# A change to a kernel

A Trainium2 kernel in raw Bass for eight cores. Each change is traced through the code before it is run; then its result is given, and at the end why.

## The inputs

From the reference program:

~~~python
D_MODEL = 1024
BATCH = 1
SEQ = 512
DEPTH = 2
ATT_HEADS = 8
ATT_KV_HEADS = 2
HEAD_DIM = 64
WINDOW = 128
ROT_DIM = HEAD_DIM // 4
ROPE_THETA = 500000.0
SGU_GROUPS = 8
SGU_GROUP_DIM = 64
CHUNK = 128
CONV_WIDTH = 3
CONV_DIM = D_MODEL
D_FF = 2816
PLE_DIM = 256
N_EVEN = (DEPTH + 1) // 2
N_ODD = DEPTH // 2
ALPHA = (2 * DEPTH) ** 0.25
BETA = (8 * DEPTH) ** -0.25
LN_EPS = 1e-5
Q_W = ATT_HEADS * HEAD_DIM
KV_W = ATT_KV_HEADS * HEAD_DIM
SGU_W = SGU_GROUPS * SGU_GROUP_DIM
AB_IN = Q_W + 2 * KV_W + 2 * SGU_W
AB_OUT = Q_W + SGU_W
kernel_name = "hybrid_gmlp_swa_shortconv_deepnorm"
_drawn_inputs = setup_inputs
def setup_inputs(seed: int = 0) -> dict:
    key = jax.random.key(seed)
    ks = jax.random.split(key, 24)
    nrm = jax.random.normal
    f32 = jnp.float32
    x = nrm(ks[0], (BATCH, SEQ, D_MODEL), f32)
    p = nrm(ks[1], (DEPTH, BATCH, SEQ, PLE_DIM), f32)
    offset = jax.random.randint(ks[2], (BATCH, 1), 0, 4096, dtype=jnp.int32)
    positions = offset + jnp.arange(SEQ, dtype=jnp.int32)[None, :]
    ln_g = 1.0 + 0.02 * nrm(ks[3], (DEPTH, 3, D_MODEL), f32)
    ln_b = 0.02 * nrm(ks[4], (DEPTH, 3, D_MODEL), f32)
    ffn_w_gate = nrm(ks[5], (DEPTH, 2, D_MODEL, D_FF), f32) * D_MODEL ** -0.5
    ffn_w_up = nrm(ks[6], (DEPTH, 2, D_MODEL, D_FF), f32) * D_MODEL ** -0.5
    ffn_w_down = nrm(ks[7], (DEPTH, 2, D_FF, D_MODEL), f32) * (D_FF ** -0.5 * BETA)
    ab_w_in = nrm(ks[8], (N_EVEN, D_MODEL, AB_IN), f32) * D_MODEL ** -0.5
    ab_sinks = nrm(ks[9], (N_EVEN, ATT_HEADS), f32)
    sgu_ln_g = 1.0 + 0.02 * nrm(ks[10], (N_EVEN, SGU_W), f32)
    sgu_ln_b = 0.02 * nrm(ks[11], (N_EVEN, SGU_W), f32)
    sgu_w_s = nrm(ks[12], (N_EVEN, SGU_GROUPS, CHUNK, CHUNK), f32) * CHUNK ** -0.5
    sgu_b_s = 1.0 + 0.1 * nrm(ks[13], (N_EVEN, SGU_GROUPS, CHUNK), f32)
    ab_w_out = nrm(ks[14], (N_EVEN, AB_OUT, D_MODEL), f32) * (AB_OUT ** -0.5 * BETA)
    sc_w_in = nrm(ks[15], (N_ODD, D_MODEL, 3 * CONV_DIM), f32) * D_MODEL ** -0.5
    sc_conv_w = nrm(ks[16], (N_ODD, CONV_WIDTH, CONV_DIM), f32) * CONV_WIDTH ** -0.5
    sc_w_out = nrm(ks[17], (N_ODD, CONV_DIM, D_MODEL), f32) * (CONV_DIM ** -0.5 * BETA)
    ple_w_proj = nrm(ks[18], (DEPTH, PLE_DIM, D_MODEL), f32) * PLE_DIM ** -0.5
    ple_w_gate = nrm(ks[19], (DEPTH, D_MODEL, D_MODEL), f32) * D_MODEL ** -0.5
    return {"x": x, "p": p, "positions": positions, "ln_g": ln_g, "ln_b": ln_b,
            "ffn_w_gate": ffn_w_gate, "ffn_w_up": ffn_w_up, "ffn_w_down": ffn_w_down,
            "ab_w_in": ab_w_in, "ab_sinks": ab_sinks, "sgu_ln_g": sgu_ln_g, "sgu_ln_b": sgu_ln_b,
            "sgu_w_s": sgu_w_s, "sgu_b_s": sgu_b_s, "ab_w_out": ab_w_out,
            "sc_w_in": sc_w_in, "sc_conv_w": sc_conv_w, "sc_w_out": sc_w_out,
            "ple_w_proj": ple_w_proj, "ple_w_gate": ple_w_gate}
def setup_inputs(seed=0):
    import zlib
    import numpy as np
    out = dict(_drawn_inputs(seed))
    spreads = {}
    factors = {'ab_sinks': 8.0, 'sgu_ln_g': 8.0, 'sgu_ln_b': 8.0, 'sgu_b_s': 3.789}
    for name, (base, spread) in spreads.items():
        noise = np.random.default_rng([zlib.crc32(name.encode()), seed]).standard_normal(out[name].shape)
        drawn = base * np.exp(spread * noise) if base else spread * noise
        out[name] = __import__('jax').numpy.asarray(drawn.astype(out[name].dtype))
    for name, factor in factors.items():
        out[name] = (out[name] * factor).astype(out[name].dtype)
    return out
~~~

## The kernel

This version passes the check below. Parts that the changes do not touch are left out, as marked.

~~~python
from contextlib import ExitStack
import concourse.bass as bass
import numpy as np
from concourse import mybir
F32 = mybir.dt.float32
F32R = mybir.dt.float32r
I32 = mybir.dt.int32
ALU = mybir.AluOpType
ACT = mybir.ActivationFunctionType
AX = mybir.AxisListType
P = 128
CORES = 8
SEQ = 512
OWN = SEQ // CORES
HALO = 2
MAIN = OWN + HALO
# ... lines 17 to 23 left out
PER = DT // QUADS
DEPTH = 2
D_FF = 2816
FT = D_FF // P
FJOBS = FT // 2
# ... lines 29 to 47 left out
def plan_slabs():
    first, n = {}, 0
    for layer in range(DEPTH):
        for half in range(2):
            for name, count in (("up", 2 * FJOBS), ("down", FT // 2)):
                first[name, layer, half] = n
                n += count
            if half == 0:
                stages = ((("q", 2), ("su", 1), ("kv", 1), ("sv", 2), ("su_rest", 1), ("mix_out", 4)) if layer == 0
                          else (("conv_in", 12), ("mix_out", 4)))
# ... lines 58 to 66 left out
    slot, after, load = [], [], []
    for n in range(n_slabs):
        at, s = min(free)
        free.remove((at, s))
        load.append(slot.count(s) + 1)
        slot.append(s)
        after.append(at)
        free.append((n + 1, s))
    return slot, after, load
def split_two_pi():
    c1 = float(np.floor(TWO_PI * 2.0 ** 9) / 2.0 ** 9)
    rest = TWO_PI - c1
    scale = 2.0 ** (11 - np.floor(np.log2(rest)))
    c2 = float(np.floor(rest * scale) / scale)
    return c1, c2, float(TWO_PI - c1 - c2)
def build_program(nc, weights, xT, pT, positions, ln_gb, sinks, sgu_gb, sgu_wT, sgu_b, conv_w,
                  consts, att_mask, sgu_mask, starts, outT):
    FIRST, N_SLABS = plan_slabs()
    GROWN_AT = FIRST["down", 0, 0] + FT // 2
    LATE_AT = FIRST["mix_out", 0] + 1
# ... lines 87 to 93 stand in the diff
    PARTS = [sum(m <= n for m in SPLIT) for n in range(N_SLABS)]
    def ring(n):
        return (PARTS[n] - 1) % RING
    def ahead(n):
        return SPLIT[min(PARTS[n] + RING, len(SPLIT)) - 1]
    ctx = ExitStack()
    with ctx:
        def sb(name, shape, dt=F32):
            return ctx.enter_context(nc.sbuf_tensor(name, shape, dt))
        def sem(name):
            return ctx.enter_context(nc.semaphore(name))
        w_hi = sb("w_hi", [P, RING, SLAB], F32R)
        w_lo, raw = [], []
        def padded(size):
            return (size + 31) // 32 * 32
        def add_slot(at):
            w_lo.append(nc.alloc_sbuf_tensor_at(f"w_lo{len(w_lo)}", [P, SLAB], F32R, offset=at))
            raw.append(nc.alloc_sbuf_tensor_at(f"raw{len(raw)}", [P, SLAB], F32, offset=at))
        def place(name, size):
# ... lines 113 to 122 left out
        first_size, main_size = padded(4 * FT * WIN), padded(4 * FT * MAIN)
        at = place("inner_space", max(2 * first_size, 2 * main_size + 4 * GROWN * SLAB) // 4)
        first_o = nc.alloc_sbuf_tensor_at("first_o", [P, FT, 2, WIN], F32R, offset=at)
        first_o_hi, first_o_lo = first_o[:, :, 0, :], first_o[:, :, 1, :]
        o_hi, o_lo = (nc.alloc_sbuf_tensor_at(f"o_{part}", [P, FT, MAIN], F32R, offset=at + i * main_size)
                      for i, part in enumerate(("hi", "lo")))
        o_pack = nc.alloc_sbuf_tensor_at("o_pack", [P, FT, 2 * OWN], F32R, offset=at)
        pack_hi, pack_lo = o_pack[:, :, 0:OWN], o_pack[:, :, OWN:2 * OWN]
# ... lines 131 to 145 left out
        for by_group in (normed, stats6, stats2, dev, shift):
            by_group["O"] = by_group["L"] = by_group["M"]
# ... lines 148 to 190 left out
        czT = sb("czT", [P, DT, HALO + MAIN])
        conv_y, conv_t = spatial["E"], spatial["M"]
        last_inner = conv_y[:, 0:2, 0:OWN]
        ple_s, ple_t = conv_c, conv_cz
        bank = [ctx.enter_context(nc.psum_tensor(f"bank{b}", [P, 512], F32)) for b in range(8)]
        loaded = [sem(f"loaded{s}") for s in range(RAW + GROWN + LATE)]
        hi_ready, lo_ready, slab_used = sem("hi_ready"), sem("lo_ready"), sem("slab_used")
# ... lines 198 to 218 left out
        low_summed, low_copied = sem("low_summed"), sem("low_copied")
# ... lines 220 to 224 left out
        for by_group in (xT_ready, x_hi_ready, x_lo_ready, var_ready, std_ready, shift_ready, normed_ready, x_turned):
            by_group["O"] = by_group["L"] = by_group["M"]
# ... lines 227 to 239 left out
        b_ready, b_turned, conv_ready, conv_hi, conv_lo = (sem(n) for n in ("b_ready", "b_turned", "conv_ready",
                                                                           "conv_hi", "conv_lo"))
# ... lines 242 to 245 left out
        TOK = {"E": EARLY, "M": MAIN, "L": MAIN, "O": OWN}
        AT = {"E": 0, "M": EARLY, "L": 0, "O": HALO}
# ... lines 248 to 250 left out
        FIRST_DOWN_BANKS, DOWN_BANKS = {"E": (4, 5), "M": (6, 7)}, {"M": (1, 3), "L": (1, 3), "O": (3, 5)}
        FIRST_X_BANKS, X_BANKS = {"E": (0, 0, 1), "M": (2, 1, 3)}, {"M": (7, 6, 2), "L": (7, 6, 2), "O": (7, 1, 2)}
        ADDED_BANKS = (7, 2)
        OUT_BANKS = ((3, 5), (3, 4))
        PLE_BANKS, GATE_BANKS = ((4, 5), (6, 4)), ((0, 6), (0, 1))
        ROWS_BANK, ROWS_AT = 3, HALF - GROUPS
        PLE_GROUP = ("L", "O")
# ... lines 258 to 261 left out
        def last_slab_of(d):
            return FIRST["down", 0, 0] + (FT * (d + 1) - 1) // BLOCKS
# ... lines 264 to 287 left out
        def x_high(k, g):
            return late_pack[:, k, 0:OWN] if g == "O" else cols(x_hi, k, g)
        def x_low(k, g):
            return late_pack[:, k, OWN:2 * OWN] if g == "O" else cols(x_lo, k, g)
# ... lines 292 to 302 left out
        def inner_places(layer, half, j):
            k = slice(2 * j, 2 * j + 2)
            if (layer, half) == PACKED_FFN:
                src = tiles(PACKED_TURN_BANK[j % 2], 2, MAIN)
                return pack_hi[:, k, :], pack_lo[:, k, :], src[:, :, HALO:MAIN]
# ... lines 308 to 311 left out
        def _(sp):
# ... lines 313 to 330 left out
            for h in range(QUADS):
                sp.wait_ge(xT_ready["M"][h], HALF_STEPS[h] * X_OF["ple", 1])
                sp.dma_start(outT[:, h * PER:(h + 1) * PER, :],
                             late_x[:, h * PER:(h + 1) * PER, HALO:MAIN]).then_inc(out_stored, 16)
# ... lines 335 to 354 left out
        def _(act):
            done, warmed = [0], [0]
            def split_to(last):
                for n in range(done[0], min(last + 1, N_SLABS)):
                    done[0] = n + 1
                    if n in DIRECT:
                        continue
                    act.wait_ge(loaded[SLOT[n]], 16 * SLOT_LOAD[n])
                    if PARTS[n] > RING:
                        act.wait_ge(slab_used, SPLIT[PARTS[n] - 1 - RING] + 1)
                    nc.scalar.activation(w_hi[:, ring(n), :], raw[SLOT[n]][:, :], ACT.Copy).then_inc(hi_ready, 1)
# ... lines 366 to 371 left out
            for h in range(QUADS):
                k = slice(h * PER, (h + 1) * PER)
                nc.scalar.activation(x_hi[:, k, :], x[:, k, :], ACT.Copy).then_inc(first_hi, 1)
            act.wait_ge(loaded[0], 16)
            for h in range(QUADS):
                for i in (2 * h, 2 * h + 1):
                    c = slice(i * PIECE, (i + 1) * PIECE)
# ... lines 379 to 381 left out
            for half, signal in enumerate((second_hi, hi_ready)):
                c = slice(half * SLAB // 2, (half + 1) * SLAB // 2)
# ... lines 384 to 397 left out
            def first_ffn():
# ... lines 399 to 402 left out
                for f in range(FT):
# ... lines 404 to 418 left out
                inner_high(FT - 1)
# ... lines 420 to 427 left out
            def ffn(layer, half):
                n0, count = FIRST["up", layer, half], FJOBS * (2 * layer + half - 1)
# ... lines 430 to 443 left out
                split_to(FIRST["down", layer, half] + 4)
                inner_high(FJOBS - 1)
                split_to(FIRST["down", layer, half] + 8)
                warm(ACT.Sqrt)
            def packed_ffn(layer, half):
                n0, count = FIRST["up", layer, half], FJOBS * (2 * layer + half - 1)
# ... lines 450 to 462 left out
                for h in range(QUADS):
                    act.wait_ge(slab_used, FIRST["ple_proj", 1] + 1)
# ... lines 465 to 475 left out
                split_to(FIRST["down", layer, half] + 4)
                inner_high(FJOBS - 1)
                split_to(FIRST["down", layer, half] + 8)
# ... lines 479 to 481 left out
                nc.scalar.activation(dev[g][0:TOK[g], 0:1], stats2[g][0:TOK[g], 1:2], ACT.Sqrt,
                                     bias=eps[0:TOK[g], 1:2]).then_inc(std_ready[g], 1)
            def normalise(g, i, h, banks):
                n = TOK[g]
                act.wait_ge(shift_ready[g], i + 1)
                nc.scalar.activation(normed[g][0:n, h * HALF:(h + 1) * HALF], sums(g, banks, h), ACT.Identity,
                                     scale=dev[g][0:n, 1:2], bias=shift[g][0:n, :]).then_inc(normed_ready[g][h], 1)
            def refresh(g, i, h, r, banks):
                act.wait_ge(x_turned[g], h + 1 if g == "E" else 3 * i + 3)
                for k in range(PER):
                    d = h * PER + k
                    ins = nc.scalar.activation(cols(x, d, g), x_tile(banks[g], d, TOK[g]), ACT.Identity,
                                               scale=gb[:, 0, i, d:d + 1], bias=gb[:, 1, i, d:d + 1])
                ins.then_inc(xT_ready[g][h], 1)
                act.wait_ge(xT_ready[g][h], r)
                nc.scalar.activation(x_high(slice(h * PER, (h + 1) * PER), g), quad(x, h, g), ACT.Copy).then_inc(x_hi_ready[g][h], 1)
            def norm(layer, which, last, banks, next_func):
                i, r = 3 * layer + which, X_OF[layer, which]
                g = "O" if (layer, which) in PACKED else "M" if (layer, which) == (0, 0) else "L"
                split_to(last + (3 if g == "L" else 2 if which < 2 else 1))
                if g == "O":
                    low_last = last - (2 if which == 1 else 1)
                    for h, (signal, count) in enumerate(((low_summed, which), (slab_used, low_last + 1))):
                        act.wait_ge(signal, count)
                        nc.scalar.activation(low_rows[:, h, :], bank[banks[g][h]][:, :], ACT.Copy).then_inc(low_copied, 1)
                    split_to(last + (4 if which == 1 else 2))
                deviation(g, i)
                normalise(g, i, 1, banks)
                if g == "O":
                    split_to(last + 2)
                refresh(g, i, 1, r, x_banks(layer, which))
                if next_func is not None:
                    split_to(last + (4 if which == 1 or layer == 0 else 3))
                    warm(next_func)
                if (layer, which) == (0, 0):
                    split_to(last + 3)
                    deviation("E", i)
                    act.wait_ge(spatial_ready, 2)
                    for h in range(QUADS):
                        normalise("E", i, h, banks)
                    split_to(last + 4)
                    for h in range(QUADS):
                        refresh("E", i, h, r, x_banks(layer, which))
            def attention_mixer():
                kv, sv_first, su_rest, out = (FIRST[n, 0] for n in ("kv", "sv", "su_rest", "mix_out"))
                act.wait_ge(setup_ready, 5)
                for i, g in enumerate("ME"):
                    split_to(sv_first + i)
                    act.wait_ge(*((main_kv_done, 1) if g == "M" else (slab_used, kv + 1)))
                    for head in range(KV):
                        c = slice(head * HEAD_DIM, (head + 1) * HEAD_DIM)
# ... lines 533 to 539 left out
                for head in range(KV):
                    rows = slice(head * HEAD_DIM, (head + 1) * HEAD_DIM)
# ... lines 542 to 574 left out
                                         bias=shift[g][0:n, :]).then_inc(v_scaled, 1)
                scale_v(0, "E")
                scale_v(1, "M")
                act.wait_ge(pv_done, 1)
                nc.scalar.activation(att_whole, tiles(PV_BANK, 2, MAIN, 2 * MAIN), ACT.Copy).then_inc(att_ready, 1)
                nc.scalar.activation(o_hi[:, 0:2, :], tiles(PV_BANK, 2, MAIN), ACT.Copy).then_inc(attT_hi, 1)
                split_to(out + 2)
                act.wait_ge(sgu_turned, 1)
                nc.scalar.activation(inner_quad(o_hi, 1), tiles(SGUT_BANK, PER, MAIN), ACT.Copy).then_inc(sguT_hi, 1)
                split_to(out + 3)
            def conv_mixer():
                n0, out = FIRST["conv_in", 1], FIRST["mix_out", 1]
                def copy_out(dst, h, b, last, signal):
                    act.wait_ge(slab_used, last + 1)
                    nc.scalar.activation(dst[0:MAIN, h * HALF:(h + 1) * HALF], bank[b][0:MAIN, :],
                                         ACT.Copy).then_inc(signal, 1)
                def turned_product(h):
                    act.wait_ge(cz_turned, h + 1)
                    nc.scalar.activation(czT[:, h * PER:(h + 1) * PER, HALO:HALO + MAIN], tiles((7, 2)[h], PER, MAIN),
# ... lines 594 to 600 stand in the diff
                split_to(n0 + 7)
                copy_out(conv_c, 1, 3, n0 + 5, c_ready)
                turned_product(0)
                split_to(n0 + 11)
                turned_product(1)
                copy_out(conv_b, 0, 5, n0 + 9, b_ready)
                split_to(out + 1)
# ... lines 608 to 613 stand in the diff
                for h in range(QUADS):
                    split_to(n0 + 2 * h + 3)
                    act.wait_ge(slab_used, n0 + 2 * h + 2)
                    if packed:
                        nc.scalar.activation(low_rows[:, h, :], bank[GATE_BANKS[layer][h]][:, :], ACT.Copy).then_inc(gate_copied, 1)
                        act.wait_ge(gate_whole, h + 1)
                    nc.scalar.activation(ple_s[0:n, h * HALF:(h + 1) * HALF], bank[GATE_BANKS[layer][h]][0:n, :],
                                         ACT.Sigmoid).then_inc(sig_ready, 1)
                if layer < DEPTH - 1:
                    split_to(n0 + 6)
                    warm(ACT.Silu)
            for layer in range(DEPTH):
                ffn(layer, 0) if layer else first_ffn()
                norm(layer, 0, FIRST["down", layer, 0] + FT // 2 - 1, down_banks(layer, 0),
                     None)
                attention_mixer() if layer == 0 else conv_mixer()
                norm(layer, 1, FIRST["mix_out", layer] + 3, {g: OUT_BANKS[layer] for g in "LO"}, ACT.Silu)
                packed_ffn(layer, 1) if (layer, 1) == PACKED_FFN else ffn(layer, 1)
                norm(layer, 2, FIRST["down", layer, 1] + FT // 2 - 1, DOWN_BANKS, ACT.Sigmoid)
                embedding(layer)
        @block.vector
        def _(dve):
# ... lines 636 to 640 left out
            def split_to(last):
                for n in range(done[0], min(last + 1, N_SLABS)):
                    done[0] = n + 1
                    if n in DIRECT:
                        continue
                    dve.wait_ge(hi_ready, PARTS[n])
                    s = ring(n)
                    nc.vector.tensor_tensor(w_lo[SLOT[n]][:, :], raw[SLOT[n]][:, :], w_hi[:, s, :].bitcast(F32),
                                            ALU.subtract).then_inc(lo_ready, 1)
            def low(dst, whole, high, signal):
                nc.vector.tensor_tensor(dst, whole, high.bitcast(F32), ALU.subtract).then_inc(signal, 1)
            for h in range(QUADS):
                dve.wait_ge(first_hi, h + 1)
                k = slice(h * PER, (h + 1) * PER)
                low(x_lo[:, k, :], x[:, k, :], x_hi[:, k, :], first_lo)
            for h in range(QUADS):
                for i in (2 * h, 2 * h + 1):
                    c = slice(i * PIECE, (i + 1) * PIECE)
# ... lines 659 to 662 left out
                    low(w_lo[0][:, c], raw[0][:, c], w_hi[:, 0, c], head_lo if i < HEAD - 1 else lo_ready)
            for half, (split, count, signal) in enumerate(((second_hi, 1, second_lo), (hi_ready, 2, lo_ready))):
                dve.wait_ge(split, count)
                c = slice(half * SLAB // 2, (half + 1) * SLAB // 2)
                low(w_lo[1][:, c], raw[1][:, c], w_hi[:, 1, c], signal)
# ... lines 668 to 695 left out
            def parameter_parts():
                link(nc.vector.tensor_scalar(nsink[:, :], nsink[:, :], -1.0, None, ALU.mult))
                dve.wait_ge(p_hi_ready, 1)
                low(p_lo[:, :], p_raw[:, :], p_hi[:, :], p_lo_ready)
# ... lines 700 to 707 left out
            def first_ffn():
                def inner_low(f):
                    dve.wait_ge(wide_hi, f + 1)
                    low(first_o_lo[:, f, :], wide[:, f % 2, 0, :], first_o_hi[:, f, :], wide_lo)
                preparations = (angles, whole_turns, coarse_angles, reduced_angles, table_angles, parameter_parts)
                for f in range(FT):
# ... lines 714 to 729 left out
                inner_low(FT - 1)
# ... lines 731 to 737 left out
            def ffn(layer, half):
                n0, count = FIRST["up", layer, half], FJOBS * (2 * layer + half - 1)
                def inner_low(j):
                    dve.wait_ge(inner_hi, count + j + 1)
                    high, dst, src = inner_places(layer, half, j)
                    low(dst, src, high, inner_lo)
# ... lines 744 to 753 left out
                split_to(FIRST["down", layer, half] + 4)
                inner_low(FJOBS - 1)
            def packed_ffn(layer, half):
                n0, count = FIRST["up", layer, half], FJOBS * (2 * layer + half - 1)
# ... lines 758 to 764 left out
                def inner_low(j):
                    dve.wait_ge(inner_hi, count + j + 1)
                    high, dst, src = inner_places(layer, half, j)
                    low(dst, src, high, inner_lo)
# ... lines 769 to 775 left out
                split_to(FIRST["down", layer, half] + 4)
# ... lines 777 to 781 left out
                n = TOK[g]
                nc.vector.bn_aggr(stats2[g][0:n, :], stats6[g][0:n, 0:parts, :]).then_inc(signal, 1)
            def scale_and_shift(g, signal):
                n = TOK[g]
                link(nc.vector.reciprocal(dev[g][0:n, 1:2], dev[g][0:n, 0:1]))
                nc.vector.scalar_tensor_tensor(out=shift[g][0:n, :], in0=stats2[g][0:n, 0:1], scalar=-1.0,
                                               in1=dev[g][0:n, 1:2], op0=ALU.mult, op1=ALU.mult).then_inc(signal, 1)
            def pair(buf, p, g):
                return cols(buf, slice(2 * p, 2 * p + 2), g)
            def split_half(h, r, g):
                steps = PART_STEPS[h]
                dve.wait_ge(xT_ready[g][h], HALF_STEPS[h] * r)
                nc.vector.tensor_copy(quad(x_hi, h, g), quad(x, h, g)).then_inc(x_hi_ready[g][h], steps)
                dve.wait_ge(x_hi_ready[g][h], steps * r)
                nc.vector.tensor_tensor(quad(x_lo, h, g), quad(x, h, g), quad(x_hi, h, g).bitcast(F32),
                                        ALU.subtract).then_inc(x_lo_ready[g][h], steps)
            def sum_statistics(g, banks, h):
                return statistics(g, [(h, sums(g, banks, h))])
            def norm(layer, which, last, banks):
# ... lines 801 to 807 stand in the diff
                    else:
                        dve.wait_ge(*((main_summed, 1) if first else (slab_used, last + 1)))
                whole_sums(0)
                sum_statistics(g, banks, 0)
                whole_sums(1)
                link(sum_statistics(g, banks, 1))
                aggregate(g, QUADS, var_ready[g])
                dve.wait_ge(std_ready[g], i + 1)
                scale_and_shift(g, shift_ready[g])
                src = x_banks(layer, which)[g]
                def scale_tile(d):
                    return nc.vector.tensor_scalar(cols(x, d, g), x_tile(src, d, n), gb[:, 0, i, d:d + 1],
                                                   gb[:, 1, i, d:d + 1], ALU.mult, ALU.add)
                def normalise(at, size):
                    return nc.vector.tensor_scalar(normed[g][0:n, at:at + size], sums(g, banks, 0)[:, at:at + size],
                                                   stats2[g][0:n, 0:1], dev[g][0:n, 1:2], ALU.subtract, ALU.mult)
                def pair_high(p):
                    dve.wait_ge(xT_ready[g][0], 4 * r - 2 + 2 * p)
                    nc.vector.tensor_copy(x_high(slice(2 * p, 2 * p + 2), g), pair(x, p, g)).then_inc(x_hi_ready[g][0], 1)
                def pair_low(p):
                    dve.wait_ge(x_hi_ready[g][0], 2 * r - 1 + p)
                    k = slice(2 * p, 2 * p + 2)
                    low(x_low(k, g), pair(x, p, g), x_high(k, g), x_lo_ready[g][0])
                if g == "O":
                    for p in range(2):
                        normalise(p * QUARTER, QUARTER).then_inc(normed_ready[g][0], 1)
                    dve.wait_ge(x_turned[g], 3 * i + 1)
                    scale_tile(0)
                    scale_tile(1).then_inc(xT_ready[g][0], 2)
                    dve.wait_ge(x_turned[g], 3 * i + 2)
                    scale_tile(2)
                    pair_high(0)
                    scale_tile(3).then_inc(xT_ready[g][0], 2)
# ... lines 841 to 847 stand in the diff
                    for d in range(PER):
                        if d % 2 == 0:
                            dve.wait_ge(x_turned[g], 3 * i + d // 2 + 1)
                        scale_tile(d).then_inc(xT_ready[g][0], 1)
                    split_half(0, r, g)
                dve.wait_ge(x_hi_ready[g][1], r)
                k = slice(PER, DT)
                low(x_low(k, g), quad(x, 1, g), x_high(k, g), x_lo_ready[g][1])
                if first:
                    dve.wait_ge(early_summed, 1)
                    sum_statistics("E", banks, 0)
                    link(sum_statistics("E", banks, 1))
                    aggregate("E", QUADS, var_ready["E"])
                    dve.wait_ge(std_ready["E"], 1)
                    scale_and_shift("E", shift_ready["E"])
                    split_to(last + 4)
                    for h in range(QUADS):
                        dve.wait_ge(x_hi_ready["E"][h], r)
                        low(quad(x_lo, h, "E"), quad(x, h, "E"), quad(x_hi, h, "E"), x_lo_ready["E"][h])
                        if h == 0:
                            gate_rest()
                split_to(last + (4 if g == "O" and which == 1 else 3))
# ... lines 870 to 880 left out
            def attention_mixer():
                q, sv_first, su_rest, out = (FIRST[n, 0] for n in ("q", "sv", "su_rest", "mix_out"))
# ... lines 883 to 885 left out
                split_to(FIRST["kv", 0])
# ... lines 887 to 896 left out
                def mask_and_max(b):
                    h, pair = slice(2 * KV * b, 2 * KV * (b + 1)), probs[0:m, :, 2 * b:2 * b + 2, :]
# ... lines 899 to 935 left out
                u, own = su[0:m, :], mixed[0:m, :]
                nc.vector.scalar_tensor_tensor(out=own, in0=u, scalar=MIX_SCALE, in1=gain[0:m, :], op0=ALU.mult, op1=ALU.mult)
                link(nc.vector.scalar_tensor_tensor(out=u, in0=u, scalar=MIX_SCALE, in1=rest[0:m, :], op0=ALU.mult, op1=ALU.mult))
                dve.wait_ge(attT_hi, 1)
                low(o_lo[:, 0:2, :], tiles(PV_BANK, 2, MAIN), o_hi[:, 0:2, :], attT_lo)
                dve.wait_ge(mixed_done, 1)
                link(nc.vector.tensor_tensor(own, own, bank[MIX_BANK][0:m, :], ALU.mult))
                nc.vector.tensor_tensor(own, own, u, ALU.add).then_inc(sgu_ready, 1)
                split_to(out + 2)
                dve.wait_ge(sguT_hi, 1)
                low(inner_quad(o_lo, 1), tiles(SGUT_BANK, PER, MAIN), inner_quad(o_hi, 1), sguT_lo)
                split_to(out + 3)
            def conv_mixer():
                n0, out, m = FIRST["conv_in", 1], FIRST["mix_out", 1], MAIN
                def gated(h):
                    c = slice(h * HALF, (h + 1) * HALF)
                    dve.wait_ge(c_ready, h + 1)
                    dve.wait_ge(slab_used, n0 + 4 * h + 4)
                    nc.vector.scalar_tensor_tensor(out=conv_cz[0:m, c], in0=conv_c[0:m, c], scalar=started[0:m, 0:1],
                                                   in1=bank[(1, 4)[h]][0:m, :], op0=ALU.mult,
                                                   op1=ALU.mult).then_inc(cz_ready, 1)
                def convolve(h, now=range(HALO + 1)):
                    dve.wait_ge(czT_ready, h + 1)
                    k = slice(h * PER, (h + 1) * PER)
                    y, t = conv_y[:, k, :], conv_t[:, k, :]
                    for tap in now:
                        z = czT[:, k, tap:tap + MAIN]
                        w = taps[:, tap, k].unsqueeze(2).broadcast_to([P, PER, MAIN])
                        link(nc.vector.tensor_tensor(y if tap == 0 else t, z, w, ALU.mult))
                        if tap > 0:
                            link(nc.vector.tensor_tensor(y, y, t, ALU.add))
                def gate_out(h):
                    k = slice(h * PER, (h + 1) * PER)
                    y = conv_y[:, k, :]
# ... lines 970 to 978 stand in the diff
                convolve(0, (0, 1))
                split_to(n0 + 8)
                gated(1)
                split_to(n0 + 9)
                convolve(0, (2,))
                split_to(out)
                gate_out(0)
                convolve(1)
                split_to(out + 1)
                gate_out(1)
                split_to(out + 2)
            def embedding(layer):
                n0, r, g = FIRST["ple_gate", layer], X_OF["ple", layer], PLE_GROUP[layer]
                n = TOK[g]
                for h in range(QUADS):
                    c = slice(h * HALF, (h + 1) * HALF)
                    split_to(n0 + 3 + (h if g == "O" else 2 * h))
                    dve.wait_ge(sig_ready, QUADS * layer + h + 1)
                    proj = ple_t[0:n, c] if g == "O" else bank[PLE_BANKS[layer][h]][0:n, :]
# ... lines 998 to 1003 left out
            for layer in range(DEPTH):
                ffn(layer, 0) if layer else first_ffn()
                norm(layer, 0, FIRST["down", layer, 0] + FT // 2 - 1, down_banks(layer, 0))
                attention_mixer() if layer == 0 else conv_mixer()
                norm(layer, 1, FIRST["mix_out", layer] + 3, {g: OUT_BANKS[layer] for g in "LO"})
                packed_ffn(layer, 1) if (layer, 1) == PACKED_FFN else ffn(layer, 1)
                norm(layer, 2, FIRST["down", layer, 1] + FT // 2 - 1, DOWN_BANKS)
                embedding(layer)
        @block.tensor
        def _(pe):
# ... lines 1014 to 1026 left out
            def x_slab(n, s, banks, g, width=HALF, refresh=None, late=None):
                per = SLAB // width
                pe.wait_ge(lo_ready, PARTS[n])
                for kk in range(per):
                    k = s * per + kk
# ... lines 1032 to 1039 left out
                    last = three_passes(bank[banks[g]][0:TOK[g], 0:width], cols(x_hi, k, g), cols(x_lo, k, g),
                                        n, slice(kk * width, (kk + 1) * width), k == 0, k == DT - 1)
                    if late is not None and kk == 1:
# ... lines 1043 to 1053 left out
            def add_x(banks, groups, start=False):
                for g in groups:
                    for k in range(DT):
                        out = bank[banks[g][k // PER]][0:TOK[g], (k % PER) * P:(k % PER + 1) * P]
                        for part in (x_hi, x_lo):
                            nc.tensor.matmul(out, cols(part, k, g), ident_r[:, :], start=start and k % PER == 0 and part is x_hi, stop=False)
            def out_slab(n, d, slabs, banks, groups, parts, done=slab_used, start=True):
                pe.wait_ge(lo_ready, PARTS[n])
                def product(kk, h, g):
                    k, c = 2 * d + kk, slice(kk * D + h * HALF, kk * D + (h + 1) * HALF)
                    return three_passes(bank[banks[g][h]][0:TOK[g], :], *parts(k, g), n, c,
                                        start and k == 0, k == 2 * slabs - 1)
                if d < slabs - 1 or "M" not in groups:
                    for kk in range(2):
                        for g in groups:
                            for h in range(QUADS):
                                last = product(kk, h, g)
                else:
                    for h in range(QUADS):
                        for kk in range(2):
                            last = product(kk, h, "M")
# ... lines 1075 to 1078 left out
            def two_passes(out, packed, high, n, c, start, stop):
                def weights_high():
                    return nc.tensor.matmul(out[:, :], packed, w_hi[:, ring(n), c], start=start, stop=stop)
                def weights_low():
                    return nc.tensor.matmul(out[0:OWN, :], high, w_lo[SLOT[n]][:, c], start=False, stop=False)
# ... lines 1084 to 1088 left out
            def whole_x_slab(n, b):
# ... lines 1090 to 1092 left out
                for k in range(PER):
                    last = nc.tensor.matmul(bank[b][0:OWN, :], cols(x, k, "O"), raw[SLOT[n]][:, k * HALF:(k + 1) * HALF],
                                            start=False, stop=False)
                last.then_inc(slab_used, 1)
            def packed_x_slab(n, s, b, refresh=None):
                pe.wait_ge(lo_ready, PARTS[n])
                for kk in range(PER):
                    k = s * PER + kk
                    h = k // PER
                    if refresh is not None and h == 0 and k % 2 == 0:
                        pe.wait_ge(x_hi_ready["O"][h], 2 * refresh - 1 + k // 2)
                        pe.wait_ge(x_lo_ready["O"][h], 2 * refresh - 1 + k // 2)
                    elif refresh is not None and k % PER == 0:
                        pe.wait_ge(x_hi_ready["O"][h], refresh)
                        pe.wait_ge(x_lo_ready["O"][h], refresh)
                    last = two_passes(bank[b], x_pack(k), x_pack(k)[:, 0:OWN], n, slice(kk * HALF, (kk + 1) * HALF), k == 0, k == DT - 1)
# ... lines 1109 to 1117 left out
            def packed_slab(n, d, slabs, banks):
                pe.wait_ge(lo_ready, PARTS[n])
                for h in range(QUADS):
                    for kk in range(2):
                        k, c = 2 * d + kk, slice(kk * D + h * HALF, kk * D + (h + 1) * HALF)
                        last = two_passes(bank[banks[h]], o_pack[:, k, :], pack_hi[:, k, :], n, c, k == 0, k == 2 * slabs - 1)
                    if d == slabs - 1 and h == 0:
                        last.then_inc(low_summed, 1)
                last.then_inc(slab_used, 1)
            def whole_slab(n, own, banks, folded, final):
                pe.wait_ge(loaded[SLOT[n]], 16 * SLOT_LOAD[n])
                for h in range(QUADS):
                    if folded is not None:
                        pe.wait_ge(low_copied, QUADS * folded + h + 1)
                        nc.tensor.matmul(bank[banks[h]][0:OWN, :], ident_r[:, OWN:2 * OWN], low_rows[:, h, :],
                                         start=False, stop=False, skip_group_check=True)
                    for kk in range(2):
                        c = slice(kk * D + h * HALF, kk * D + (h + 1) * HALF)
                        last = nc.tensor.matmul(bank[banks[h]][0:OWN, :], own(kk), raw[SLOT[n]][:, c], start=False,
                                                stop=final and kk == 1, skip_group_check=True)
                    if final and h == 0:
                        last.then_inc(half_summed, 1)
                last.then_inc(slab_used, 1)
            def turn(out, src, n, width=P):
                return nc.tensor.transpose(out, src, ident[0:n, 0:n])
            def down(layer, half, ready, between):
                n0, banks = FIRST["down", layer, half], DOWN_BANKS
                for d in range(FT // 2):
                    ready(d)
                    out_slab(n0 + d, d, FT // 2, banks, "M", main_parts)
                    if d == 0:
                        add_x(banks, "L")
# ... lines 1150 to 1159 left out
            def first_down():
                n0 = FIRST["down", 0, 0]
                def turn_tile(d):
                    pe.wait_ge(tile_whole, d + 1)
                    h, c = d // PER, slice((d % PER) * P, (d % PER + 1) * P)
# ... lines 1165 to 1172 left out
                pe.wait_ge(wide_summed, 2 * FT - 2)
                for b in range(DT * FT):
                    d, k = divmod(b, FT)
                    n, c = n0 + b // BLOCKS, slice(b % BLOCKS * P, (b % BLOCKS + 1) * P)
# ... lines 1177 to 1188 left out
                    last = nc.tensor.matmul(out[:, 0:WIN], w_lo[SLOT[n]][:, c], first_o_hi[:, k, :], start=False, stop=k == FT - 1)
                    if k == FT - 1:
# ... lines 1191 to 1207 left out
            def first_ffn():
# ... lines 1209 to 1211 left out
                for f in range(FT):
# ... lines 1213 to 1216 left out
                    for i, b in enumerate(WIDE_BANKS[f % 2]):
                        for k in range(DT):
# ... lines 1219 to 1228 left out
                            c = slice((2 * k + i) * P, (2 * k + i + 1) * P)
# ... lines 1230 to 1235 left out
            def ffn(layer, half, refresh, late=None):
                n0, count = FIRST["up", layer, half], FJOBS * (2 * layer + half - 1)
                def turn_inner(j):
# ... lines 1239 to 1241 left out
                    for kk in range(2):
                        last = turn(bank[TURN_BANK][:, kk * MAIN:(kk + 1) * MAIN],
                                    inner[0:MAIN, j % 2, kk * P:(kk + 1) * P], MAIN)
# ... lines 1245 to 1251 left out
                down(layer, half, lambda d: pe.wait_ge(inner_lo, count + d + 1), lambda: turn_inner(FJOBS - 1))
            def packed_ffn(layer, half, refresh):
                pe.wait_ge(zero_ready, 1)
                n0, down0, count = FIRST["up", layer, half], FIRST["down", layer, half], FJOBS * (2 * layer + half - 1)
# ... lines 1256 to 1258 left out
                def turn_inner(j):
# ... lines 1260 to 1264 left out
                    for kk in range(2):
                        last = turn(bank[PACKED_TURN_BANK[j % 2]][:, kk * MAIN + HALO:(kk + 1) * MAIN],
                                    inner[0:OWN, j % 2, kk * P:(kk + 1) * P], OWN)
# ... lines 1268 to 1280 left out
                slabs = FT // 2 - 1
                for d in range(slabs):
                    pe.wait_ge(inner_lo, count + d + 1)
                    packed_slab(down0 + d, d, slabs, DOWN_BANKS["O"])
                    if d == 0:
                        make_whole(FJOBS - 1)
                        turn_inner(FJOBS - 2)
                        add_packed_x(DOWN_BANKS["O"])
# ... lines 1289 to 1291 left out
                whole_slab(down0 + slabs, lambda kk: last_inner[:, kk, :], DOWN_BANKS["O"], 1, True)
# ... lines 1293 to 1306 left out
            def norm(layer, which, between=None):
                pe.wait_ge(p_hi_ready, 1)
                keep_warm(BEFORE_TURN[layer, which])
                if (layer, which) in PACKED:
                    turn_x("O", 3 * layer + which, X_BANKS)
                    if between is not None:
                        between()
                    keep_warm(AFTER_TURN[layer, which])
                else:
                    turn_x("M", 3 * layer + which, X_BANKS, between or (lambda: keep_warm(BETWEEN_TURNS)))
            def attention_mixer():
                q, su_first, kv, sv_first, su_rest, out = (FIRST[n, 0] for n in ("q", "su", "kv", "sv", "su_rest", "mix_out"))
# ... lines 1319 to 1345 left out
                for g in range(KV):
                    pe.wait_ge(probs_ready, g + 1)
                    for j in range(QT):
                        c = slice(j * m, (j + 1) * m)
# ... lines 1350 to 1352 left out
                banks = {"M": OUT_BANKS[0]}
                pe.wait_ge(gelu_v, 2)
                add_x(banks, "M", start=True)
# ... lines 1356 to 1363 left out
                for i, g in enumerate("EM"):
                    n = TOK[g]
                    pe.wait_ge(v_scaled, i + 1)
                    for grp in range(GROUPS):
                        c = slice(grp * GROUP_DIM, (grp + 1) * GROUP_DIM)
# ... lines 1369 to 1379 left out
                for kk in range(2):
                    for h in range(QUADS):
                        last = nc.tensor.matmul(bank[OUT_BANKS[0][h]][0:m, :], att_whole[:, kk, :],
                                                raw[SLOT[out + 1]][:, kk * D + h * HALF:kk * D + (h + 1) * HALF], start=False, stop=False)
# ... lines 1384 to 1386 left out
                    out_slab(out + d, d, 4, banks, "M", main_parts, start=False)
            def conv_mixer():
                n0, out, m = FIRST["conv_in", 1], FIRST["mix_out", 1], MAIN
                def turn_cz(h):
                    pe.wait_ge(cz_ready, h + 1)
                    for k in range(PER):
                        d = h * PER + k
                        last = turn(bank[(7, 2)[h]][:, k * m:(k + 1) * m], conv_cz[0:m, d * P:(d + 1) * P], m)
                    last.then_inc(cz_turned, 1)
                def turn_b(h):
                    pe.wait_ge(b_ready, h + 1)
                    for k in range(PER):
                        d = h * PER + k
                        last = turn(bank[(0, 1)[h]][:, k * m:(k + 1) * m], conv_b[0:m, d * P:(d + 1) * P], m)
                    last.then_inc(b_turned, 1)
                x_job(n0, 0, X_OF[1, 0])
                x_job(n0 + 2, 1)
                x_job(n0 + 4, 3)
                turn_cz(0)
# ... lines 1406 to 1420 stand in the diff
                pe.wait_ge(p_lo_ready, 1)
                for kk, h in parts:
                    c = slice((layer * PLE_T + kk + 1) * MAIN - tokens, (layer * PLE_T + kk + 1) * MAIN)
                    last = three_passes(bank[PLE_BANKS[layer][h]][0:tokens, :], p_hi[:, c], p_lo[:, c], n,
                                        slice(kk * D + h * HALF, kk * D + (h + 1) * HALF), kk == 0, kk == PLE_T - 1)
                if (PLE_T - 1, QUADS - 1) in parts:
                    last.then_inc(slab_used, 1)
            def embedding(layer):
                n0, g = FIRST["ple_gate", layer], PLE_GROUP[layer]
                m = TOK[g]
                def turn_added(h):
                    pe.wait_ge(ple_ready, QUADS * layer + h + 1)
                    for k in range(PER):
                        d = h * PER + k
                        last = turn(bank[ADDED_BANKS[h]][:, k * m:(k + 1) * m], ple_t[0:m, d * P:(d + 1) * P], m)
                    last.then_inc(ple_turned, 1)
                def make_whole(h):
                    pe.wait_ge(gate_copied, h + 1)
                    add_low_rows(GATE_BANKS[layer][h], h, gate_whole)
                if g == "O":
# ... lines 1441 to 1473 left out
def window(core):
    first = OWN * core - HALO - EARLY
# ... lines 1476 to 1488 left out
def kernel(x, p, positions, ln_g, ln_b, ffn_w_gate, ffn_w_up, ffn_w_down, ab_w_in, ab_sinks, sgu_ln_g,
# ... lines 1490 to 1505 left out
    for layer in range(DEPTH):
        for half in range(2):
# ... lines 1508 to 1510 left out
            if (layer, half) == (0, 0):
                tiled = wd[layer, half].reshape(FT, P, DT, P).transpose(1, 2, 0, 3)
                stream.append(tiled.reshape(P, FT // 2, SLAB).transpose(1, 0, 2))
# ... lines 1514 to 1536 left out
    def core_inputs(core):
# ... lines 1538 to 1543 left out
        main = max(OWN * core - HALO, 0)
        pw = np.zeros((DEPTH, MAIN, PLE_T * P), np.float32)
        pw[:, main - (OWN * core - HALO):] = p[:, main:end]
        sw = np.zeros((WIN, GROUPS, MAIN), np.float32)
        bias = np.zeros((MAIN, GROUPS), np.float32)
        for i in range(main - (OWN * core - HALO), MAIN):
            t = OWN * core - HALO + i
# ... lines 1551 to 1555 left out
        own = {
# ... lines 1557 to 1561 left out
        return {**shared, **{name: np.ascontiguousarray(a) for name, a in own.items()}}
# ... lines 1563 to 1570 left out
~~~

## The check

Each version is built for the chip and then run in the instruction-level simulator with its race detector on. The run must end, and the outputs must be finite and agree with the reference within bounds. A version can fail by a data race, a semaphore race, a deadlock, NaN or inf, wrong values, a read of memory that it has not written, or a refusal by the build. The simulator fills memory that was never written with NaN and refuses most reads of bytes that still belong to an earlier tile.

## Change 1, to the kernel above

~~~diff
--- before.py
+++ after.py
@@ -87,7 +87,7 @@
     SLOT, SLOT_AFTER, SLOT_LOAD = plan_slots(N_SLABS, [(GROWN_AT, RAW + s) for s in range(GROWN)] +
                                              [(LATE_AT, RAW + GROWN + s) for s in range(LATE)])
     DIRECT = {FIRST["q", 0], FIRST["up", 0, 1], FIRST["ple_gate", 0], FIRST["up", 1, 0], FIRST["conv_in", 1],
-              FIRST["mix_out", 1] + 2, FIRST["mix_out", 1] + 3, FIRST["down", 1, 1] + FT // 2 - 1,
+              FIRST["mix_out", 1] + 1, FIRST["mix_out", 1] + 3, FIRST["down", 1, 1] + FT // 2 - 1,
               FIRST["mix_out", 0] + 1,
               *(FIRST["up", 1, 1] + 2 * j for j in WHOLE_JOBS)}
     SPLIT = [n for n in range(N_SLABS) if n not in DIRECT]
@@ -594,7 +594,7 @@
                                          ACT.Copy).then_inc(czT_ready, 1)
                 def high(h):
                     act.wait_ge(conv_ready, h + 1)
-                    k = slice(h * PER, (h + 1) * PER)
+                    k = slice(h * PER, h * PER + 2)
                     nc.scalar.activation(pack_hi[:, k, :], conv_y[:, k, HALO:MAIN], ACT.Copy).then_inc(conv_hi, 1)
                 split_to(n0 + 3)
                 copy_out(conv_c, 0, 0, n0 + 1, c_ready)
@@ -608,6 +608,7 @@
                 high(0)
                 copy_out(conv_b, 1, 6, n0 + 11, b_ready)
                 split_to(out + 3)
+                high(1)
                 warm(ACT.Sqrt)
             def embedding(layer):
                 n0, n, packed = FIRST["ple_gate", layer], TOK[PLE_GROUP[layer]], PLE_GROUP[layer] == "O"
@@ -801,7 +802,7 @@
                 i, r, first = 3 * layer + which, X_OF[layer, which], (layer, which) == (0, 0)
                 g = "O" if (layer, which) in PACKED else "M" if (layer, which) == (0, 0) else "L"
                 n = TOK[g]
-                split_to(last + ((3 if which == 1 else 1) if g == "O" else 3 if which == 2 else 2))
+                split_to(last + ((2 if which == 1 else 1) if g == "O" else 3 if which == 2 else 2))
                 def whole_sums(h):
                     if h == 0:
                         dve.wait_ge(half_summed, i + 1)
@@ -841,7 +842,7 @@
                     pair_low(0)
                     pair_high(1)
                     pair_low(1)
-                    split_to(last + 4 - which)
+                    split_to(last + (4 - which))
                 else:
                     for p in range(2):
                         normalise(p * QUARTER, QUARTER).then_inc(normed_ready[g][0], 1)
@@ -970,9 +971,9 @@
                     dve.wait_ge(b_turned, h + 1)
                     nc.vector.scalar_tensor_tensor(out=y, in0=y, scalar=MIX_SCALE, in1=tiles((0, 1)[h], PER, MAIN),
                                                    op0=ALU.mult, op1=ALU.mult).then_inc(conv_ready, 1)
-                    if h == 0:
-                        dve.wait_ge(conv_hi, 1)
-                        low(pack_lo[:, k, :], y[:, :, HALO:MAIN], pack_hi[:, k, :], conv_lo)
+                    dve.wait_ge(conv_hi, h + 1)
+                    k = slice(h * PER, h * PER + 2)
+                    low(pack_lo[:, k, :], conv_y[:, k, HALO:MAIN], pack_hi[:, k, :], conv_lo)
                 split_to(n0 + 5)
                 gated(0)
                 split_to(n0 + 7)
@@ -1406,15 +1407,17 @@
                 x_job(n0 + 6, 4)
                 x_job(n0 + 8, 5, between=lambda: turn_cz(1))
                 x_job(n0 + 10, 6, between=lambda: turn_b(0))
+                def own(d):
+                    return lambda kk: conv_y[:, 2 * d + kk, HALO:MAIN]
                 pe.wait_ge(conv_lo, 1)
-                for d in range(2):
-                    packed_slab(out + d, d, 2, OUT_BANKS[1])
-                    if d == 0:
-                        turn_b(1)
-                        add_x({"O": OUT_BANKS[1]}, "O")
+                packed_slab(out, 0, 3, OUT_BANKS[1])
+                turn_b(1)
+                add_x({"O": OUT_BANKS[1]}, "O")
+                whole_slab(out + 1, own(1), OUT_BANKS[1], None, False)
+                pe.wait_ge(conv_lo, 2)
+                packed_slab(out + 2, 2, 3, OUT_BANKS[1])
                 pe.wait_ge(conv_ready, 2)
-                for d in (2, 3):
-                    whole_slab(out + d, lambda kk: conv_y[:, 2 * d + kk, HALO:MAIN], OUT_BANKS[1], 0 if d == 2 else None, d == 3)
+                whole_slab(out + 3, own(3), OUT_BANKS[1], 0, True)
             def embedding_products(layer, parts):
                 n, tokens = FIRST["ple_proj", layer], TOK[PLE_GROUP[layer]]
                 pe.wait_ge(lo_ready, PARTS[n])
~~~

### Trace

1. Hunks in order.
 - DIRECT: `FIRST["mix_out", 1] + 2` becomes `+ 1`. With out = `FIRST["mix_out", 1]`, slabs out and out+2 are split, while out+1 and out+3 are used whole. SPLIT, PARTS and ring positions follow.
 - ACT `high(h)`: the slice shrinks from four tiles to two, 0:2 for h=0 and 4:6 for h=1, in `pack_hi`.
 - ACT: `high(1)` is added after `split_to(out + 3)`; it touches `conv_ready` and `conv_hi`.
 - DVE `norm`: the opening `split_to` for which=1, g="O" goes from last+3 to last+2.
 - DVE `norm`: parentheses only.
 - DVE `gate_out`: both halves now wait `conv_hi >= h + 1` and write two tiles of `pack_lo`, incrementing `conv_lo`.
 - PE `conv_mixer`: the order is now packed out, `turn_b(1)`, `add_x`, whole out+1, packed out+2, whole out+3. It touches banks 3 and 4 (`OUT_BANKS[1]`), `low_summed` and `slab_used`.

2. DIRECT against the users. `packed_slab` needs `w_hi`, `w_lo` and `lo_ready`, and it is called for out and out+2, both in SPLIT. `whole_slab` reads `raw[SLOT[n]]` after `loaded`, and it is called for out+1 and out+3, both direct, so nothing overwrites their raw bytes with a low part. The store of `w_lo` over `raw` at the same offset is therefore confined to the right slabs.

3. Are the tiles packed_slab reads all written? `packed_slab(out, 0, 3)` reads k=0,1. `high(0)` writes `pack_hi` 0:2, and `gate_out(0)` writes `pack_lo` 0:2 after `dve.wait_ge(conv_hi, 1)`. PE waits `conv_lo >= 1`. `packed_slab(out + 2, 2, 3)` reads k=4,5; `high(1)` and `gate_out(1)` write 4:6, and PE waits `conv_lo >= 2`. Tiles 2, 3, 6 and 7 of the packed buffer are not read in this product, so the shrink leaves no gap.

4. Whole slabs read `conv_y` directly. `own(1)` takes tiles 2,3, and `own(3)` takes 6,7. Tiles 2,3 are complete at `conv_ready` 1. ACT waits for that before `conv_hi` 1, DVE waits for that before `conv_lo` 1, and PE waits for `conv_lo` 1. Tiles 6,7 have the direct `pe.wait_ge(conv_ready, 2)`. The shapes are [P, OWN] against [P, 512] in F32, the same form as the earlier lambda; legality is unchanged.

5. Could the added waits form a cycle? DVE `gate_out(1)` needs `b_turned` 2. PE gives that from `turn_b(1)` after packed out, which needs only `conv_lo` 1 and the split of out. DVE then waits `conv_hi` 2 from `high(1)`. ACT reaches `high(1)` after `split_to(out + 3)`, whose only new split is out+2. That split needs its load and the ring slot used RING splits earlier. RING is at least 2, since `w_hi[:, 1, c]` is written at the head, so the slab awaited is n0+11 or earlier, already consumed. `conv_lo` 2 comes from DVE before its `split_to(out + 2)`, which needs `hi_ready` from ACT's earlier split. No cycle appears.

6. DVE norm with last = out+3: `split_to(out + 5)`. ACT does `split_to(last + 2)`, also out+5, before its low copies. Ring slots for these need at most slab out+2 used with RING 2, which PE reaches without `low_copied`. That closes the shortened split.

7. Accumulation flags. Packed out starts each bank at `k == 0`; `stop` falls at `k == 5`, in out+2. `add_x` and whole out+1 use start=False on rows 0:64. The Trainium skill's PSUM page says a matmul without the first flag adds where the bit is set, and the start matmul wrote all 128 rows and 512 columns of the bank. The final whole slab follows a stop but passes `skip_group_check=True`. The sums are arithmetically complete if the fold is taken at the right time.

8. When is the fold taken? For out+2, d=2 equals slabs−1, so `low_summed` rises after h=0, meaning bank 3 is finished. Bank 4 (h=1) is finished only at `last.then_inc(slab_used, 1)` at the end of that slab, when `slab_used` is out+3.

9. The reader is ACT `norm(1, 1)`: `low_last = last - (2 if which == 1 else 1)`, which is out+3−2 = out+1. The diff does not touch it. The pairs are `(low_summed, which)` = `low_summed >= 1` for h=0, and `(slab_used, low_last + 1)` = `slab_used >= out + 2` for h=1. Previously out+1 was the last packed slab, so out+2 meant bank 4 was complete.

10. Run with new numbers. After packed out, `slab_used` = out+1. After whole out+1 it is out+2. PE then issues out+2: four matmuls in bank 3, then `low_summed` = 1, then four in bank 4, then `slab_used` = out+3. ACT passes the h=0 wait, copies bank 3 into `low_rows[:, 0, :]`, then meets `slab_used >= out + 2`, already true. It reads all of `bank[4]` into `low_rows[:, 1, :]`.

11. Does anything else hold that read behind the bank 4 matmuls? ACT's preceding waits are `low_summed >= 1`, `split_to(out + 5)` and `conv_ready` 2. The `low_summed` increment is on the bank 3 matmul, and bank 4's matmuls come after it on PE. A `split_to(out + 5)` ring wait could name out+2 only if RING is 2 and both out+4 and out+5 are split. WHOLE_JOBS makes some even up slabs direct, and the values of RING and WHOLE_JOBS are in lines left out. Even so, the printed wait that guards the read names the wrong slab. With any deeper ring, ACT's read of bank 4 and PE's writes to it are unordered, over the same partitions. The PSUM page makes simultaneous access by two engines to one bank and quadrant a collision.

12. Later consumers: whole out+3 waits `low_copied` 1 and 2, so a premature copy would also feed an incomplete low part for tiles 4,5 into the sum. That is a consequence of the same fault. `low_summed` counts for which=2 stay at 2, and packed FFN's own `low_last` = last−1 still names its last packed slab.

13. Weighing: operands, buffers, flags and waits in the mixer close. The one stale line is `low_last`, off by one slab now that the last packed slab is out+2. The forecast is a race between ACT's copy of bank 4 and PE's h=1 matmuls of slab out+2, met before any value comparison.

Verdict before the run: it fails with a data race (chance of passing: 5 in 100).

### Result

The version failed with a data race.

~~~text
PsumBankConflict: PSUM bank conflict (core 0): Activation READ(bank4) and the earlier PE WRITE(bank4) both use PSUM bank 4, partitions 0-31, and nothing orders them: the earlier instruction is PE instruction #2568 and engine Activation is only synchronized with PE instructions through #2564.
Prior Instruction I-5568 :  PE Matmult out=[dt.float32@bank4_set:[[512, 128], [1, 512]]] in=[dt.float32r@w_hi_set+5632:[[8192, 128], [1, 512]], dt.float32r@o_pack_78_set+640:[[2816, 128], [1, 128]]] start_tensor_calc=False stop_tensor_calc=True tile_size=(128, 128) tile_position=(0, 0)  update:S[slab_used]++1
Current Instruction I-1322 : ACT Activation wait:S[slab_used]>=129 out=[dt.float32r@low_rows_91_set+512:[[1024, 128], [1, 512]]] in=[dt.float32@bank4_set:[[512, 128], [1, 512]], 0, 1, 0] func=ActivationFunctionType.Copy  update:S[low_copied]++1
~~~

## Trying a fix

Step 9 of the trace found it. The Activation waits for `slab_used` >= 129, which is `low_last + 1`, so out is 127. PE's Matmult I-5568 reads `o_pack` at 640, tile 5, in slab out+2 and updates `slab_used` afterwards. The wait must name that slab.

~~~diff
--- before.py
+++ after.py
@@ -501,5 +501,5 @@
                 split_to(last + (3 if g == "L" else 2 if which < 2 else 1))
                 if g == "O":
-                    low_last = last - (2 if which == 1 else 1)
+                    low_last = last - 1
                     for h, (signal, count) in enumerate(((low_summed, which), (slab_used, low_last + 1))):
                         act.wait_ge(signal, count)
~~~

The copy of bank 4 now waits for `slab_used` >= 130, raised by the last matmul of out+2. For which=2 the value stays the same. A deadlock is the new risk, but PE reaches out+2 without `low_copied`: `high(1)` and both engines' splits of that slab come earlier. The 8192 stride of `w_hi` gives four ring places, so the early splits do not need out+3. Hidden slot waits in left-out lines remain a small risk. Chance of passing: 90 in 100.

The patched version passed the check.

The pass confirms that the wait for the last packed slab closes the reported conflict and brings no deadlock; the patched version was not run on a chip. It cures the fault and adds no more order than the copy of bank 4 needs, since every packed product in that bank comes first. It gives up only the unsafe early copy, and keeps the whole of change 1.

## Why change 1 failed

The rule that decides the case is on the Trainium skill's PSUM page: two engines may not use one bank and quadrant at once. Before the change out+1 was the last packed slab, so the same count came from the last packed matmul in bank 4. After the change that count comes from whole slab out+1, ahead of the packed products of out+2. The page says that the chip raises `PSUM_COLLISION` and a colliding read mostly gets wrong data, so a run on a chip can give wrong results.

The trace in hindsight. The forecast was right. Steps 8 to 10 decided it, and they hold. Step 11 left RING open because its value is not printed. The message's row step of 8192 for `w_hi`, with slabs of 2 × 1024 elements, gives RING 4. The ring wait behind `split_to(out + 5)` then reaches back to n0+11 at the latest, never to out+2, so it cannot cover the read.

To carry over. When a change reorders the slabs of an accumulation, recompute every wait on another engine that names a slab by a fixed offset from the last one, and check that its count still follows the last write that the reader must include, and that any later write to that bank waits for the read.
